# A change to a kernel

A Trainium2 kernel in raw Bass. Each change is traced through the code before it is run; then its result is given, and at the end why.

## The inputs

From the reference program:

~~~python
D_MODEL = 1024
BATCH = 1
SEQ = 128
DEPTH = 2
DEC_BATCH = 1
DEC_SEQ = 256
PAST_LEN = 128
GRID_W = 64
HEAD_DIM = 64
NA_HEADS = 4
NA_WIN_H = 8
NA_WIN_W = 16
MLA_HEADS = 6
MLA_Q_RANK = 256
MLA_KV_RANK = 128
MLA_NOPE_DIM = 64
MLA_ROPE_DIM = 32
MLA_V_DIM = 64
MLA_QK_DIM = MLA_NOPE_DIM + MLA_ROPE_DIM
SWA_HEADS = 6
SWA_KV_HEADS = 2
SWA_WINDOW = 128
ROPE_BASE = 10000.0
Q_BLOCK = 128
N_EXPERTS = 16
N_EXPERT_GROUPS = 4
EXPERTS_PER_GROUP = N_EXPERTS // N_EXPERT_GROUPS
TOP_K = 2
D_EXPERT = 512
RMS_EPS = 1e-6
N_MOD = 6
NA_IN = 3 * NA_HEADS * HEAD_DIM
MLA_IN = MLA_Q_RANK + MLA_KV_RANK + MLA_ROPE_DIM
SWA_IN = (SWA_HEADS + 2 * SWA_KV_HEADS) * HEAD_DIM
IN_WIDTH = NA_IN + MLA_IN + SWA_IN
MIX_WIDTH = NA_HEADS * HEAD_DIM + MLA_HEADS * MLA_V_DIM + SWA_HEADS * HEAD_DIM
kernel_name = "hybrid_prefix_flow_trunk_step"
~~~

The reference program's inputs, by name, type and shape:

~~~text
x_prompt: float32 [1, 128, 1024]
x_sample: float32 [1, 256, 1024]
c: float32 [1, 1024]
cache_na_k: float32 [1, 2, 128, 4, 64]
cache_na_v: float32 [1, 2, 128, 4, 64]
cache_mla_ckv: float32 [1, 2, 128, 128]
cache_mla_kpe: float32 [1, 2, 128, 32]
cache_swa_k: float32 [1, 2, 128, 2, 64]
cache_swa_v: float32 [1, 2, 128, 2, 64]
c_ctx: float32 [1024]
w_ada: float32 [2, 1024, 6144]
b_ada: float32 [2, 6144]
g_attn: float32 [2, 1024]
w_in: float32 [2, 1024, 1824]
g_mla_q: float32 [2, 256]
w_mla_qb: float32 [2, 256, 576]
g_mla_kv: float32 [2, 128]
w_mla_kvb: float32 [2, 128, 768]
na_rpb: float32 [2, 4, 15, 31]
swa_sink: float32 [2, 6]
w_out: float32 [2, 1024, 1024]
g_ffn: float32 [2, 1024]
w_router: float32 [1024, 16]
b_router: float32 [16]
w_gate: float32 [2, 16, 1024, 512]
w_up: float32 [2, 16, 1024, 512]
w_down: float32 [2, 16, 512, 1024]
g_final: float32 [1024]
~~~

## The kernel

This version passes the check below. Parts that the changes do not touch are left out, as marked.

~~~python
from contextlib import ExitStack
import numpy as np
import concourse.bass as bass
from concourse import mybir
F32 = mybir.dt.float32
F32R = mybir.dt.float32r
BF16 = mybir.dt.bfloat16
I32 = mybir.dt.int32
ALU = mybir.AluOpType
ACT = mybir.ActivationFunctionType
AX = mybir.AxisListType
P = 128
# ... lines 13 to 28 left out
NE, NG, EPG, TOPK = 16, 4, 4, 2
# ... lines 30 to 37 left out
BIG = 2048.0
TW = 2 * GW
DRS = 2 * GR - 1
SLOTS = 6
CW = 4096
N_ADA, N_IN, N_OUT = 12, 4, 2
PASSES = NT
MOE_CH = 3 * NE
# ... lines 46 to 58 left out
LAYER_AT = [0, MOE_AT[0] + MOE_CH]
assert all((a + b) % SLOTS == 0 for a, b in zip(MOE_AT, LAYER_AT)) and LAYER_AT[1] % SLOTS == 0
# ... lines 61 to 70 left out
def constants():
# ... lines 72 to 111 left out
    put("before", np.tile((e[None, :] < e[:, None]).astype(np.float32).reshape(1, 16), (P, 1)))
    put("tokid", i[:, None] + P * np.arange(NT)[None, :] - BIG)
# ... lines 114 to 117 left out
def ada_in_step(i):
    if i % 2 or i // 2 > len(ADA_ATT):
        return []
    k = i // 2
    return [f"A{x}{c}" for x, c in ADA_ATT[k:k + 1]] + ([f"B{x}{c}" for x, c in ADA_ATT[k - 1:k]] if k else [])
# ... lines 123 to 125 left out
def job_order():
    order = ["vecA", "vecB"] + [f"x{t}{h}" for t in range(NT) for h in range(2)]
    for l in range(DEPTH):
# ... lines 129 to 132 left out
        for i in range(NS + LAG_PV):
            if i < NS:
                n.append(f"S{i}")
            n += ENTRY.get(i, [])
            if l == 0:
                n += ada_in_step(i)
            if 0 <= i - LAG_T < NS:
# ... lines 140 to 156 left out
        before = {busy[k] for k in taken if busy[k] is not None}
# ... lines 158 to 164 left out
STEPS = [(pair, t) for pair in PAIR_ORDER for t in range(NT)]
NS = len(STEPS)
# ... lines 167 to 182 left out
def build(nc, A, C_dram, O):
    with ExitStack() as ctx:
        def sb(name, shape, dt=F32):
            return ctx.enter_context(nc.sbuf_tensor(name, shape, dt))
        def both(name, shape):
            with ExitStack() as first:
                plain = first.enter_context(nc.sbuf_tensor(name, shape, F32))
            return plain, sb(name + "_r", shape, F32R)
        def sem(name):
            return ctx.enter_context(nc.semaphore(name))
        ring, ring_r = zip(*(both(f"ring{i}", [P, CW]) for i in range(SLOTS)))
        cst = sb("cst", [P, KEPT_W])
        zT = sb("zT", [P, KT, T])
        hT = sb("hT", [P, KT, T])
        vT = sb("vT", [P, 2, P])
        modT = sb("modT", [P, DEPTH, 48, 2])
        gain = sb("gain", [P, 2, KT, 2])
        sil = sb("sil", [P, 3, 16])
        sil32 = sb("sil32", [P, KT, 32])
        arow = sb("arow", [P, 512])
        identb = sb("identb", [P, P], BF16)
        swab = sb("swab", [P, 2 * TS], BF16)
        sinks = sb("sinks", [P, DEPTH, SH])
        ns = sb("ns", [P, 6, NT])
        st = sb("st", [P, 4, 6, 2])
        nsink = sb("nsink", [P, DEPTH, 3, 2])
        wr = sb("wr", [P, KT, NE])
# ... lines 210 to 217 stand in the diff
        wkvb = sb("wkvb", [P, MH * (ND + VD)])
        WORK = 16384
        work, work_r = both("work", [P, WORK])
        at = [0]
        def carve(n, base=None, src=work):
            if base is not None:
                at[0] = base
            a = at[0]
            at[0] += n
            assert at[0] <= WORK, at[0]
            return src[:, a:a + n]
        def c3(v, a):
            return v.rearrange("p (a b) -> p a b", a=a)
        xrows = c3(carve(NT * D, 0), NT)
        vecs = c3(carve(2 * P), 2)
        swaf = carve(2 * TS)
        qna = c3(carve(2 * T, 0), 2)
        kna = c3(carve(2 * TK), 2)
        vna = c3(carve(4 * NAH * HD), 4)
        kpeT = carve(TK)
        mq = c3(carve(MH * T), MH)
        mk_at = at[0]
        mk = c3(carve(MH * TK), MH)
        mv = c3(carve(4 * MH * VD), 4)
        swq = c3(carve(3 * T), 3)
        swk = carve(TK)
# ... lines 244 to 339 left out
        s_oneh = sem("s_oneh")
        s_slotp = sem("s_slotp")
        s_slot = sem("s_slot")
        s_gcol = sem("s_gcol")
        s_rest = sem("s_rest")
        s_g = [sem(f"s_g{i}") for i in range(2)]
        s_xt = sem("s_xt")
        s_xh = sem("s_xh")
        s_xs = sem("s_xs")
        s_hi = sem("s_hi")
        s_lo = sem("s_lo")
        s_hu = sem("s_hu")
        s_gd = sem("s_gd")
        s_gu = sem("s_gu")
        s_sg = sem("s_sg")
        s_a = sem("s_a")
        s_at = sem("s_at")
        s_ah = sem("s_ah")
        s_as = sem("s_as")
        s_y = sem("s_y")
        s_ys = sem("s_ys")
# ... lines 361 to 364 left out
        s_gf = {(l, p): [sem(f"s_g_{l}{p}{i}") for i in range(2)] for l in range(DEPTH) for p in range(1, PASSES)}
        s_scf = {(l, p): [sem(f"s_sc_{l}{p}{i}") for i in range(2)] for l in range(DEPTH) for p in range(1, PASSES)}
        s_further = sem("s_further")
        s_land = [sem(f"s_land{i}") for i in range(SLOTS)]
        s_land2 = [sem(f"s_landf{i}") for i in range(SLOTS)]
        s_fill = [sem(f"s_fill{b}") for b in range(NB)]
        s_evac = [sem(f"s_evac{b}") for b in range(NB)]
        def wait(eng, s, v):
            if isinstance(v, int) and v <= 0:
                return
            eng.wait_ge(s, v)
# ... lines 376 to 399 left out
                self.n += 1
                ins.then_inc(self.s, 1)
                self.eng.wait_ge(self.s, self.n)
        def landed(l, k):
            slot, n = k % SLOTS, LAYER_AT[l] + k
            more = sum(parts - 1 for l2 in range(l + 1) for name, parts in PARTS.items()
                       for at_ in [STREAM[l2].index(name)] if at_ % SLOTS == slot and LAYER_AT[l2] + at_ <= n)
            return slot, 16 * (n // SLOTS + 1 + more)
        def arrived(eng, l, name):
            slot, v = landed(l, STREAM[l].index(name))
            eng.wait_ge(s_land[slot], v)
            return ring[slot][:]
        def sel(cond):
            return slice(TP, T) if cond == 0 else slice(0, TP)
        def further_passes(eng, most, run, skip, p=1):
            with eng.If(most > P * p):
                run(p)
                if p + 1 < PASSES:
                    further_passes(eng, most, run, skip, p + 1)
            with eng.Else():
                skip(p, PASSES - p)
        block = ctx.enter_context(nc.Block())
        def place(e_half, kind):
            pos = 3 * (1 + e_half) - 1 + kind
            return pos % SLOTS, pos // SLOTS
        def moe_land(l, p, slot, use):
# ... lines 426 to 432 stand in the diff
            if isinstance(e, int) and e in (0, NE):
                return first + (kind if e == 0 else MOE_CH - 1)
            return 3 * e - 1 + kind + first
        def gathers(l, p):
            return (s_g, [l * k for k in G_PASS]) if p == 0 else (s_gf[l, p], [0, 0])
        def scatters(l, p):
            return (s_sc, l * SC_PASS) if p == 0 else (s_scf[l, p], 0)
        def last_reader(l, k):
            kind, *x = STREAM[l][k]
            if kind == "ada":
                return (l, f"A{x[0]}{x[1]}")
            return (l, {"in": ("nak1", "nav2", "swv2", "swq2"), "out": ("op3", "op7")}[kind][x[0]])
        def ring_after_experts(sp, slot, n):
            s, back = ((s_gu, 1), (s_y, 2), (s_gd, 0), (s_gu, 0), (s_y, 1), (s_y, 0))[slot]
            sp.wait_ge(s, n * NE - back)
        wg_d = A["w_gate"].rearrange("l e (p k) n -> l e p (k n)", p=P)
        wu_d = A["w_up"].rearrange("l e (p k) n -> l e p (k n)", p=P)
        wd_d = A["w_down"].rearrange("l e (p k) n -> l e p (k n)", p=P)
        @block.sync
        def _(sp):
            sp.dma_start(cst[:], C_dram[:, 0:KEPT_W]).then_inc(s_const, 16)
            row = 0
            for name, n in (("b_ada", DEPTH * 48), ("g_attn", DEPTH * KT), ("g_ffn", DEPTH * KT)):
                sp.dma_start(vecs[row:row + n, 0, :], A[name].rearrange("l (j p) -> (l j) p", p=P)).then_inc(s_vec, 16)
                row += n
            sp.dma_start(vecs[0:8, 1, :], A["c"].rearrange("o (j p) -> (o j) p", p=P)).then_inc(s_vec, 16)
# ... lines 459 to 465 left out
            def chunk(l, k, parts):
                slot = k % SLOTS
                if k >= SLOTS:
                    is_filled(sp, last_reader(l, k - SLOTS))
                elif l > 0:
                    if k == 4:
                        sp.wait_ge(s_yl[NT - 1], 16 * l)
                    ring_after_experts(sp, slot, PASSES * (l - 1) + 1)
# ... lines 474 to 506 left out
            for l in range(DEPTH):
# ... lines 508 to 518 left out
                def stream(p):
                    n = PASSES * l + p
                    def before(slot):
                        if p == 0:
                            is_filled(sp, last_reader(l, MOE_AT[l] - SLOTS + slot))
# ... lines 524 to 529 left out
                    def step(i, u):
                        e = 2 * i + 1 + u
                        for kind, (w, s, back) in enumerate(((wg_d, s_gd, 1), (wu_d, s_gu, 1), (wd_d, s_y, 2))):
                            slot, use = place(u, kind)
                            if isinstance(i, int) and i == 0 and use == 0:
                                before(slot)
                            elif isinstance(i, int) and i == 0:
                                sp.wait_ge((s_gd, s_gu)[slot], n * NE + 1)
                            else:
                                sp.wait_ge(s, e + n * NE - back)
                            load(l, p, slot, use, w, e - (kind == 2))
                    step(0, 0)
                    step(0, 1)
                    with sp.Fori(1, NE // 2 - 1) as i:
                        step(i, 0)
                        step(i, 1)
                    step(NE // 2 - 1, 0)
                    sp.wait_ge(s_gd, n * NE + NE - 1)
# ... lines 548 to 553 left out
                def skip_streams(p, many):
                    for s in s_land2:
                        wait(sp, s, 16 * (MOE_CH // SLOTS) * ((PASSES - 1) * l + p - 1))
                        for _ in range(many):
                            sp.sem_inc(s, 16 * MOE_CH // SLOTS)
# ... lines 559 to 568 left out
        def _(pe):
# ... lines 570 to 615 left out
            for l in range(DEPTH):
# ... lines 617 to 750 left out
                def turn(i):
                    fill_begin((l, f"T{i}"))
                    b = two_banks((l, f"T{i}"), 512)
                    for s in range(2):
                        pe.wait_ge(s_nrm, 2 * (l * NS + i) + s + 1)
# ... lines 756 to 758 left out
                def values(i):
# ... lines 760 to 764 left out
                    if t == 0:
                        wait(pe, s_o, l * 8 + i // 3 - 1)
# ... lines 767 to 774 left out
                for i in range(NS + LAG_PV):
                    if i < NS:
                        scores(i)
                    entry(i)
                    for j in ada_in_step(i) if l == 0 else []:
                        ada(j)
                    if 0 <= i - LAG_T < NS:
# ... lines 782 to 813 left out
                for j in route[3:5]:
                    ada(j)
                pe.wait_ge(s_mask, l + 1)
                m = rw[:, 4, :].rearrange("p (t e) -> p t e", t=NT)
                b = fill_begin((l, "rank"))
                for t in range(NT):
                    for t2 in range(t):
                        mm(b[:, t * NE:(t + 1) * NE], ones, m[:, t2, :], start=(t2 == 0), stop=False)
                    last = mm(b[:, t * NE:(t + 1) * NE], cv("tri"), m[:, t, :], start=(t == 0), stop=True)
                filled((l, "rank"), last)
                for t in range(NT):
                    last = mm(banks[7][:, 0:NE], ones, m[:, t, :], start=(t == 0), stop=(t == NT - 1))
                last.then_inc(s_counted, 1)
                for j in route[5:]:
                    ada(j)
                for bk in range(NB):
                    pe.wait_ge(s_evac[bk], sum(JOB[j][0] == bk for j in LIST[:LIST.index((l, "y00") if l else (1, BETWEEN[0]))]))
                def experts(p):
                    n = PASSES * l + p
                    for q in range(NG):
                        pe.wait_ge(s_oneh, n * NG + q + 1)
                        for t in range(NT):
                            for e in range(EPG):
                                c = e * 4
                                last = mm(bS[q][:, c:c + 4], onehot[:, q % 2, t, e, :], vals[:, t, q * EPG + e, :],
                                          start=(t == 0 and e == 0), stop=(t == NT - 1), skip_group_check=True)
# ... lines 840 to 846 stand in the diff
                    def product(outs, x_hi, x_lo, slot, m, done):
                        nk = CW // 512 // len(outs)
                        hi, lo = (w.rearrange("p (k b n) -> p k b n", k=nk, n=512) for w in (w_hi[:, slot % 2, :], ring_r[slot][:]))
                        pe.wait_ge(s_hi, m + 1)
                        for half, b in enumerate(outs):
                            for k in range(nk):
                                mm(b[:], x_hi[:, k, :], hi[:, k, half, :], start=(k == 0), stop=False)
                                last = mm(b[:], x_lo[:, k, :], hi[:, k, half, :], start=False, stop=False)
                        last.then_inc(s_hu, 1)
                        pe.wait_ge(s_lo, m + 1)
                        for half, b in enumerate(outs):
                            for k in range(nk):
# ... lines 859 to 865 stand in the diff
                    def down(e, slot):
                        pe.wait_ge(s_as, n * NE + e + 1)
                        wait(pe, s_ys, n * NE + e)
                        product(bY, aT_hi, aT_lo, slot, chunk_no(l, p, e + 1, 2), s_y)
                    def turn_a(e):
                        pe.wait_ge(s_a, n * NE + e + 1)
                        for k in range(4):
                            last = turn_(bA[:, k * P:(k + 1) * P], sa[:, k::4], ident)
                        last.then_inc(s_at, 1)
                    g0, g1 = gathers(l, p)[1]
                    tokens(0, 0, g0 + 16)
                    pe.wait_ge(s_slot, NG * n + 3)
                    gate_up(0, (0, 1))
# ... lines 879 to 888 stand in the diff
                    step(0, 1)
# ... lines 890 to 908 stand in the diff
                        pe.wait_ge(s_ys, done * NE)
                    ada(j, 1)
                pe.wait_ge(s_ys, done * NE)
                for t in range(NT):
                    pe.wait_ge(s_ysum, l * NT + t + 1)
                    for h in range(2):
                        turn4((l, f"y{t}{h}"), lambda k: yl[:, t, 0, (4 * h + k) * P:(4 * h + k + 1) * P])
                    if t:
                        for h in range(2):
                            piece_sums(l + 1, t - 1, h)
                    for j in BETWEEN_ROWS if (l, t) == (0, 0) else []:
                        ada(j, 1)
                for h in range(2):
                    piece_sums(l + 1, NT - 1, h)
                for j in BETWEEN_SUMS if l == 0 else []:
                    ada(j, 1)
            spread("nfb", roots_before(DEPTH, 0) + 1)
            for h in range(2):
                if h == 0:
                    pe.wait_ge(s_hv, 4 * norm_no(DEPTH, 0) + 1)
                else:
                    read_out(pe, "nfb")
                for t in range(NT):
                    turn4(f"fo{t}{h}", lambda k: hT[:, 4 * h + k, t * P:(t + 1) * P])
        @block.scalar
        def _(act):
# ... lines 935 to 972 left out
            for l in range(DEPTH):
# ... lines 974 to 1023 left out
                def exps(i):
                    pair, t = STEPS[i]
                    n = P if t == 0 else T
                    r = i % 4
                    if i >= 3:
                        is_filled(act, (l, f"T{i - 3}"))
                    if i == 0:
                        is_filled(act, (l, "mq5"))
                    if i == 1:
                        act.wait_ge(s_qkv, 3 * (l + 1))
                        is_filled(act, (l, "rows1"))
                    if i == 2:
                        act.wait_ge(s_kpr, l + 1)
                        is_filled(act, (l, "rows2"))
                    act.wait_ge(s_max, l * NS + i + 1)
                    take(act, (l, f"S{i}"))
                    b = two_banks((l, f"S{i}"), n)
                    for s in range(2):
                        ins = A_(pr[(2 * i + s) % 6][:, 0:n], b[:, s], ACT.Exp, bias=st[:, r, 0, s:s + 1],
                                 accum_out=st[:, r, 1, s:s + 1])
                    evac((l, f"S{i}"), ins)
                    if pair >= 5:
                        A_(st[:, r, 3, :], st[:, r, 2, :], ACT.Exp).then_inc(s_snk, 1)
                def turned(i):
                    n = P if STEPS[i][1] == 0 else T
                    if i >= 2:
                        act.wait_ge(s_pv, l * NS + i - 1)
                    take(act, (l, f"T{i}"))
# ... lines 1052 to 1062 stand in the diff
                    ada_row(l, j)
                modulate(l, 1)
                if l + 1 < DEPTH:
                    act.wait_ge(s_bmw, 16 * (l + 2))
                copy((l, "router"), rlog, T)
                read_out(act, (l, "routerT"))
                A_(rw[:, 0, :], rw[:, 0, :], ACT.Exp, scale=-1.0).then_inc(s_rexp, 1)
                for t in range(NT):
                    copy((l, f"hr{t}0"), hrow[t][:, 0:512], 512)
                    copy((l, f"hr{t}1"), hrow[t][:, 512:1024], 512)
                    read_out(act, (l, f"hr{t}1"))
                    act.dma_start(hscr[t * P:(t + 1) * P, :], hrow[t]).then_inc(s_hscr, 16)
                for j in route[3:]:
                    ada_row(l, j)
                def experts(p):
                    n = PASSES * l + p
                    def upper(e, kind, slot, i=0, use=0):
                        m = chunk_no(l, p, e, kind)
                        s, v = moe_land(l, p, slot, use)
                        act.wait_ge(s, v + 16 * i)
                        if not (isinstance(e, int) and e == 0):
                            act.wait_ge(s_hu, m - 1)
# ... lines 1085 to 1091 stand in the diff
                    def silu(e):
                        act.wait_ge(s_gd, n * NE + e + 1)
                        wait(act, s_at, n * NE + e)
                        A_(sa, bG[:], ACT.Silu).then_inc(s_sg, 1)
                    def turned_upper(e):
                        act.wait_ge(s_at, n * NE + e + 1)
                        wait(act, s_y, n * NE + e)
                        A_(aT_hi, bA[:].rearrange("p (k s) -> p k s", k=4), ACT.Copy).then_inc(s_ah, 1)
                    def rows_out(e, par, stored):
                        act.wait_ge(s_y, n * NE + e + 1)
                        wait(act, scatters(l, p)[0][par], stored)
                        A_(ysb[:, par, 0:512], bY[0][:], ACT.Copy)
                        A_(ysb[:, par, 512:1024], bY[1][:], ACT.Copy).then_inc(s_ys, 1)
                    wait(act, s_y, n * NE)
                    upper(0, 0, 0)
                    upper(0, 1, 1)
                    tokens_upper(0)
                    upper(1, 0, place(0, 0)[0], 0, place(0, 0)[1])
                    silu(0)
                    tokens_upper(1)
                    upper(1, 1, place(0, 1)[0], 0, place(0, 1)[1])
                    turned_upper(0)
                    def step(i, u, last=False):
                        e = 2 * i + 1 + u
                        slot, use = place(u, 2)
                        upper(e, 2, slot, i, use)
                        silu(e)
# ... lines 1119 to 1128 stand in the diff
                    step(0, 1)
                    with act.Fori(1, NE // 2 - 1) as i:
# ... lines 1131 to 1144 stand in the diff
                act.wait_ge(s_sc[1], (l + 1) * SC_PASS)
                act.wait_ge(s_further, (PASSES - 1) * (l + 1))
                for t in range(NT):
                    act.dma_start(yl[:, t], yscr.rearrange("(k t p) d -> t p k d", k=TOPK, p=P)[t]).then_inc(s_yl[t], 16)
                for j in BETWEEN_LAST + BETWEEN_ROWS if l == 0 else []:
                    ada_row(1, j)
            piece_squares(lambda t, h: (DEPTH - 1, f"y{t}{h}"))
            for t in range(NT):
                copy(f"fo{t}0", xrows[:, t, 0:512], 512)
        @block.vector
        def _(v):
            tt, ts, stt, tc = (nc.vector.tensor_tensor, nc.vector.tensor_scalar, nc.vector.scalar_tensor_tensor,
                               nc.vector.tensor_copy)
            chain = Chain(v, s_chainv)
            v.wait_ge(s_const, 16)
            tc(identb[:], ident)
            v.wait_ge(s_swaf, 16)
            tc(swab[:], swaf)
            for name, i, n in (("vecA", 0, P), ("vecB", 1, 30)):
                b = take(v, name)
                evac(name, tc(vT[:, i, 0:n], b[:, 0:n]))
            read_out(v, "vecB")
            tc(sil[:, 0, :], vT[:, 1, 0:16]).then_inc(s_silx, 1)
            v.wait_ge(s_silx, 2)
            chain(ts(sil[:, 2, :], sil[:, 1, :], 1.0, None, ALU.add))
            chain(nc.vector.reciprocal(sil[:, 1, :], sil[:, 2, :]))
# ... lines 1171 to 1178 left out
            def rsqrt(j, nfeat):
# ... lines 1180 to 1191 left out
                chain(ts(ns[:, 4, :].bitcast(I32), x.bitcast(I32), 1, None, ALU.logical_shift_right))
                ts(xh, x, -0.5, None, ALU.mult)
                chain(ts(y.bitcast(I32), ns[:, 4, :].bitcast(I32), -1.0, 1597463007.0, ALU.mult, ALU.add))
# ... lines 1195 to 1242 left out
            for l in range(DEPTH):
# ... lines 1244 to 1336 left out
                def out(nth):
# ... lines 1338 to 1340 left out
                    v.wait_ge(s_pv, l * NS + 3 * (nth + 1))
                    tc(hT[:, pair, :], bO[nth % 2][:, 0:T]).then_inc(s_o, 1)
                for i in range(NS + LAG_PV + 1):
                    if i < NS:
                        top(i)
                    if 1 <= i <= NS:
                        norm(i - 1)
                    for j in ada_in_step(i) if l == 0 else []:
# ... lines 1349 to 1397 left out
                beaten(R[3], R[5], NT * NG)
                chain(ts(R[5], R[5], TOPK - 0.5, None, ALU.is_lt))
                chain(tt(R[6], R[3], R[5], ALU.mult))
                chain(nc.vector.tensor_reduce(R[7][:, 0:NT * NG], g4(R[6]), AX.X, ALU.add))
                beaten(R[7][:, 0:NT * NG], R[8][:, 0:NT * NG], NT)
                chain(ts(R[8][:, 0:NT * NG], R[8][:, 0:NT * NG], 0.5, None, ALU.is_lt))
                tt(g4(R[4]), g4(R[5]), R[8][:, 0:NT * NG].unsqueeze(2).to_broadcast([P, NT * NG, EPG]), ALU.mult)\
# ... lines 1405 to 1414 left out
                chain(tt(cmp1, spread4(R[4], "i"), before.unsqueeze(1).to_broadcast([P, NT * NG, EPG, EPG]), ALU.mult))
# ... lines 1416 to 1425 left out
                def experts(p):
                    n = PASSES * l + p
                    if p:
                        ts(rank, rank, -float(P), None, ALU.add).then_inc(s_rest, 1)
                        v.wait_ge(s_rest, (PASSES - 1) * l + p)
                        v.wait_ge(s_y, n * NE)
                        for k in range(2):
                            v.wait_ge(gathers(l, p - 1)[0][k], gathers(l, p - 1)[1][k] + G_PASS[k])
                            v.wait_ge(scatters(l, p - 1)[0][k], scatters(l, p - 1)[1] + SC_PASS)
                    rk = te(rank)
                    def slots(q):
                        v.wait_ge(s_slotp, NG * n + q + 1)
                        sl = bS[q][:, 0:4 * EPG].rearrange("p (e c) -> p e c", c=4)
                        c = slice(EPG * q, EPG * (q + 1))
                        ts(idxg[:, c], sl[:, :, 0], BIG, None, ALU.add)
                        ts(idxs[:, c], sl[:, :, 1], BIG, None, ALU.add)
                        nc.vector.tensor_reduce(gsl[:, c], sl[:, :, 2:4], AX.X, ALU.add).then_inc(s_slot, 1)
                    for q in range(NG):
                        if q >= 2:
                            slots(q - 2)
                        for t in range(NT):
                            ins = tt(onehot[:, q % 2, t], cv("iota").unsqueeze(1).to_broadcast([P, EPG, P]),
                                     rk[:, t, q * EPG:(q + 1) * EPG].unsqueeze(2).to_broadcast([P, EPG, P]), ALU.is_equal)
                        ins.then_inc(s_oneh, 1)
                    slots(NG - 2)
                    def rest(e, kind, slot):
                        m = chunk_no(l, p, e, kind)
# ... lines 1453 to 1459 stand in the diff
                        ins.then_inc(s_xs, 1)
                    def activate(e, par):
                        tc(gcol[:, par:par + 1], gsl[:, e:e + 1] if isinstance(e, int) else gsl[:, bass.ds(e, 1)]).then_inc(s_gcol, 1)
                        v.wait_ge(s_gcol, n * NE + e + 1)
                        v.wait_ge(s_gu, n * NE + e + 1)
                        v.wait_ge(s_sg, n * NE + e + 1)
                        stt(sa, bU[:], gcol[:, par:par + 1], sa, ALU.mult, ALU.mult).then_inc(s_a, 1)
                    def turned_rest(e):
                        v.wait_ge(s_ah, n * NE + e + 1)
                        tt(aT_lo, bA[:].rearrange("p (k s) -> p k s", k=4), aT_hi.bitcast(F32), ALU.subtract).then_inc(s_as, 1)
                    rest(0, 0, 0)
                    slots(NG - 1)
                    tokens_rest(0)
                    if p == 0:
                        v.wait_ge(s_counted, l + 1)
                        chain(nc.vector.tensor_reduce(cnt[:, 0:1], banks[7][:, 0:NE], AX.X, ALU.max))
                        tc(cnti[:, 0:1], cnt[:, 0:1]).then_inc(s_cnt, 1)
                    v.wait_ge(s_slot, NG * (n + 1))
                    rest(0, 1, 1)
                    activate(0, 0)
                    tokens_rest(1)
                    rest(1, 0, place(0, 0)[0])
                    turned_rest(0)
                    rest(1, 1, place(0, 1)[0])
                    def step(i, u, last=False):
# ... lines 1485 to 1493 stand in the diff
                    step(0, 0)
                    step(0, 1)
                    with v.Fori(1, NE // 2 - 1) as i:
# ... lines 1497 to 1509 stand in the diff
                def add_rows(t):
                    v.wait_ge(s_yl[t], 16 * (l + 1))
                    tt(yl[:, t, 0, :], yl[:, t, 0, :], yl[:, t, 1, :], ALU.add).then_inc(s_ysum, 1)
                for j in BETWEEN_LAST if l == 0 else []:
                    ada(1, j)
                add_rows(0)
                for t in range(NT):
                    cond = 1 if t == 0 else 0
                    for h in range(2):
                        if h and t + 1 < NT:
                            add_rows(t + 1)
                            for j in BETWEEN_ROWS if (l, t) == (0, 0) else []:
                                ada(1, j)
                        b = take(v, (l, f"y{t}{h}"))
                        for k in range(4):
                            x = zT[:, 4 * h + k, t * P:(t + 1) * P]
                            ins = stt(x, b[:, k * P:(k + 1) * P], modT[:, l, 40 + 4 * h + k, cond:cond + 1], x, ALU.mult, ALU.add)
                        evac((l, f"y{t}{h}"), ins)
                read_out(v, (l, "y21"))
            rsqrt((DEPTH, 0), D)
            normalise_last("nfb")
            for t in range(NT):
                b = take(v, f"fo{t}1")
                evac(f"fo{t}1", tc(xrows[:, t, 512:1024], b[:]))
        @block.gpsimd
        def _(g):
# ... lines 1536 to 1542 stand in the diff
            g.dma_start(brt[:], A["b_router"].rearrange("(o e) -> o e", o=1).to_broadcast([P, NE])).then_inc(s_bs, 16)
            g.dma_start(wr[:], A["w_router"].rearrange("(k p) e -> p k e", p=P)).then_inc(s_bs, 16)
            for i in range(DEPTH * NAH):
                g.dma_start(bpad[DRS * i:DRS * (i + 1), GW - NWW:GW + NWW - 1],
                            A["na_rpb"][i // NAH, i % NAH, NWH - GR:NWH + GR - 1, :]).then_inc(s_bp, 16)
            g.wait_ge(s_bp, 16 * DEPTH * NAH)
            def masked_bias(l):
                for qr in range(GR):
                    for h in range(NAH):
                        src = bass.AP(bscr.tensor, ((l * NAH + h) * DRS + GR - 1 - qr) * GW * TW + GW - 1,
                                      [[TW - 1, GW], [GW * TW, GR], [1, GW]])
                        dst = bm_made[GW * (qr % 2):GW * (qr % 2 + 1), NAH * (qr // 2) + h, :]
                        g.dma_start(dst.rearrange("p (r c) -> p r c", r=GR), src).then_inc(s_bmd, 16)
                g.wait_ge(s_bmd, 16 * GR * NAH * (l + 1))
                b3 = bm_made.rearrange("p h (r c) -> p (h r) c", c=GW)
                nc.gpsimd.tensor_tensor(b3, b3, cv("colmask").unsqueeze(1).to_broadcast([P, 2 * NAH * GR, GW]), ALU.add)\
                    .then_inc(s_masked, 1)
                g.wait_ge(s_masked, l + 1)
                g.dma_start(bmscr[:, l, :], bm_made.rearrange("p h n -> p (h n)")).then_inc(s_bmw, 16)
                g.wait_ge(s_bmw, 16 * (l + 1))
            for l in range(DEPTH):
                is_filled(g, (0, "cq0") if l == 0 else (l - 1, "y21"))
                if l == 0:
                    read_out(g, "vecB")
                chain(nc.gpsimd.memset(ckp[:, 0:ND], 0.0))
                for dst, src in ((cnk, A["cache_na_k"][0, l].rearrange("t h d -> t (h d)")), (cck, A["cache_mla_ckv"][0, l]),
# ... lines 1569 to 1573 left out
                g.dma_start(wkvb[:], A["w_mla_kvb"][l]).then_inc(s_lat, 16)
                if l == 0:
                    nrow = DEPTH * NAH * DRS
                    g.dma_start(bscr.rearrange("r (q c) -> r q c", q=GW), bpad[0:nrow, :].unsqueeze(1).to_broadcast([nrow, GW, TW]))\
                        .then_inc(s_bscr, 16)
                    g.wait_ge(s_bscr, 16)
                    masked_bias(0)
                read_out(g, (l, "cache2"))
                g.dma_start(bm.rearrange("p h n -> p (h n)"), bmscr[:, l, :]).then_inc(s_bm, 16)
                g.wait_ge(s_kr, l + 1)
                nc.gpsimd.tensor_copy(mk[ND:QKD, :, :], kpeT[ND:QKD, :].unsqueeze(1).to_broadcast([RD, MH, TK])).then_inc(s_kpr, 1)
                read_out(g, (l, "rows2"))
                for name, src in (("new_na_k", rows_o[:, 0:2 * P]), ("new_mla_ckv", rows_o[:, 2 * P:3 * P]),
                                  ("new_swa_k", rows_o[:, 3 * P:4 * P]), ("new_mla_kpe", rows_o[:, 4 * P:4 * P + RD]),
                                  ("new_na_v", vna[:, 0, :]), ("new_swa_v", swv[:, 0, :])):
                    dst = O[name][0, l]
                    if len(dst.shape) == 3:
                        dst = dst.rearrange("t h d -> t (h d)")
                    g.dma_start(dst, src).then_inc(s_store, 16)
                g.wait_ge(s_bs, 16 * 4)
                g.wait_ge(s_o, 8 * (l + 1))
                nc.gpsimd.memset(wr32[:, :, NE:32], 0.0).then_inc(s_wr, 1)
                nc.gpsimd.tensor_copy(wr32[:, :, 0:NE], wr[:]).then_inc(s_wr, 1)
                if l + 1 < DEPTH:
                    masked_bias(l + 1)
                g.wait_ge(s_hscr, 16 * NT * (l + 1))
# ... lines 1600 to 1608 stand in the diff
                        if e < 2:
                            continue
                        g.wait_ge(s_ys, n * NE + e - 1)
                        g.indirect_dma_start(yscr, bass.IndirectOffsetOnAxis(ap=idxs[:, e - 2:e - 1], axis=0), ysb[:, e % 2, :], None,
                                             bounds_check=bound_y, oob_is_err=False).then_inc(scatters(l, p)[0][e % 2], 16)
                experts(0)
                g.wait_ge(s_cnt, l + 1)
                most = g.value_load(cnti[0:1, 0:1], min_val=0, max_val=T)
                def experts_and_scatters(p):
                    experts(p)
                    for k in range(2):
                        g.wait_ge(gathers(l, p)[0][k], G_PASS[k])
                        g.wait_ge(scatters(l, p)[0][k], SC_PASS)
                    g.sem_inc(s_further, 1)
                further_passes(g, most, experts_and_scatters, lambda p, many: g.sem_inc(s_further, many))
INS = ["x_prompt", "x_sample", "c", "cache_na_k", "cache_na_v", "cache_mla_ckv", "cache_mla_kpe", "cache_swa_k",
       "cache_swa_v", "c_ctx", "w_ada", "b_ada", "g_attn", "w_in", "g_mla_q", "w_mla_qb", "g_mla_kv", "w_mla_kvb", "na_rpb",
       "swa_sink", "w_out", "g_ffn", "w_router", "b_router", "w_gate", "w_up", "w_down", "g_final"]
OUTS = [("y_prompt", (1, TP, D)), ("y_sample", (1, TS, D)), ("new_na_k", (1, DEPTH, TP, NAH, HD)),
        ("new_na_v", (1, DEPTH, TP, NAH, HD)), ("new_mla_ckv", (1, DEPTH, TP, KR)), ("new_mla_kpe", (1, DEPTH, TP, RD)),
        ("new_swa_k", (1, DEPTH, TP, SKV, HD)), ("new_swa_v", (1, DEPTH, TP, SKV, HD))]
def kernel(**inputs):
    import numpy as _np
    import concourse.bacc as _bacc
    from concourse import mybir as _mybir
    from concourse.bass_utils import run_bass_kernel_spmd as _run
# ... lines 1635 to 1646 left out
~~~

## The check

Each version is built for the chip and then run in the instruction-level simulator with its race detector on. The run must end, and the outputs must be finite and agree with the reference within bounds. A version can fail by a data race, a semaphore race, a deadlock, NaN or inf, wrong values, a read of memory that it has not written, or a refusal by the build. The simulator fills memory that was never written with NaN and refuses most reads of bytes that still belong to an earlier tile.

## Change 1, to the kernel above

~~~diff
--- before.py
+++ after.py
@@ -210,8 +210,8 @@
         brt = sb("brt", [P, NE])
         cnt = sb("cnt", [P, 4])
         cnti = sb("cnti", [P, 2], I32)
-        idxg = sb("idxg", [P, NE + 1], I32)
-        idxs = sb("idxs", [P, NE + 1], I32)
+        idxg = sb("idxg", [P, NE], I32)
+        idxs = sb("idxs", [P, NE], I32)
         gsl = sb("gsl", [P, NE])
         gcol = sb("gcol", [P, 2])
         wqb = sb("wqb", [P, 2, MH * QKD])
@@ -426,7 +426,7 @@
             if p == 0:
                 return s_land[slot], landed(l, MOE_AT[l] + SLOTS * use + slot)[1]
             return s_land2[slot], 16 * ((MOE_CH // SLOTS) * ((PASSES - 1) * l + p - 1) + use + 1)
-        G_PASS = (16 * (NE // 2 + 1), 16 * (NE // 2))
+        G_PASS = (16 * (NE // 2), 16 * (NE // 2))
         SC_PASS = 16 * (NE // 2)
         def chunk_no(l, p, e, kind):
             first = MOE_CH * (PASSES * l + p)
@@ -840,7 +840,7 @@
                         last.then_inc(s_slotp, 1)
                     def tokens(e, par, land):
                         pe.wait_ge(gathers(l, p)[0][par], land)
-                        wait(pe, s_xs, n * (NE + 1) + e)
+                        wait(pe, s_xs, n * NE + e)
                         for k in range(KT):
                             last = turn_(bX[k // 4][:, (k % 4) * P:(k % 4 + 1) * P], grow[:, par, k::KT], ident)
                         last.then_inc(s_xt, 1)
@@ -859,7 +859,7 @@
                                 last = mm(b[:], x_hi[:, k, :], lo[:, k, half, :], start=False, stop=(k == nk - 1))
                         last.then_inc(done, 1)
                     def gate_up(e, slots):
-                        pe.wait_ge(s_xs, n * (NE + 1) + e + 1)
+                        pe.wait_ge(s_xs, n * NE + e + 1)
                         wait(pe, s_a, n * NE + e)
                         product([bG], xs_hi, xs_lo, slots[0], chunk_no(l, p, e, 0), s_gd)
                         product([bU], xs_hi, xs_lo, slots[1], chunk_no(l, p, e, 1), s_gu)
@@ -879,10 +879,11 @@
                     tokens(1, 1, g1 + 16)
                     pe.wait_ge(s_slot, NG * (n + 1))
                     turn_a(0)
-                    def step(i, u):
+                    def step(i, u, last=False):
                         e = 2 * i + 1 + u
                         gate_up(e, [place(u, kind)[0] for kind in range(2)])
-                        tokens(e + 1, u, (g0 if u == 0 else g1) + 16 * i + 32)
+                        if not last:
+                            tokens(e + 1, u, (g0 if u == 0 else g1) + 16 * i + 32)
                         down(e - 1, place(u, 2)[0])
                         turn_a(e)
                     step(0, 0)
@@ -890,19 +891,19 @@
                     with pe.Fori(1, NE // 2 - 1) as i:
                         step(i, 0)
                         step(i, 1)
-                    step(NE // 2 - 1, 0)
+                    step(NE // 2 - 1, 0, last=True)
                     down(NE - 1, SLOTS - 1)
                 experts(0)
                 pe.wait_ge(s_cnt, l + 1)
                 most = pe.value_load(cnti[0:1, 0:1], min_val=0, max_val=T)
                 def skip_experts(p, many):
                     pe.wait_ge(s_y, NE * (PASSES * l + p))
-                    for s, k in ((s_slotp, NG), (s_xt, NE + 1), (s_hu, MOE_CH), (s_gd, NE), (s_gu, NE), (s_at, NE),
+                    for s, k in ((s_slotp, NG), (s_xt, NE), (s_hu, MOE_CH), (s_gd, NE), (s_gu, NE), (s_at, NE),
                                  (s_y, NE)):
                         pe.sem_inc(s, many * k)
                 further_passes(pe, most, experts, skip_experts)
                 done = PASSES * (l + 1)
-                pe.wait_ge(s_xs, done * (NE + 1))
+                pe.wait_ge(s_xs, done * NE)
                 pe.wait_ge(s_as, done * NE)
                 for j in BETWEEN_LAST if l == 0 else []:
                     if JOB[1, j][0] == 5:
@@ -1052,11 +1053,14 @@
                     evac((l, f"T{i}"), A_(pt[i % 2][:, :, 0:n], two_banks((l, f"T{i}"), n), ACT.Copy))
                 for i in range(NS + LAG_T):
                     entry(i)
-                    for j in ada_in_step(i) if l == 0 else []:
+                    pieces = ada_in_step(i) if l == 0 else []
+                    if pieces and i < NS:
+                        exps(i)
+                    for j in pieces:
                         ada_row(l, j)
                     if i >= LAG_T:
                         turned(i - LAG_T)
-                    if i < NS:
+                    if i < NS and not pieces:
                         exps(i)
                 squares_behind_out(l)
                 for j in route[0:3]:
@@ -1085,7 +1089,7 @@
                             act.wait_ge(s_lo, m - 1)
                         A_(w_hi[:, slot % 2, :], ring[slot][:], ACT.Copy).then_inc(s_hi, 1)
                     def tokens_upper(e):
-                        act.wait_ge(s_xt, n * (NE + 1) + e + 1)
+                        act.wait_ge(s_xt, n * NE + e + 1)
                         wait(act, s_gu, n * NE + e)
                         A_(xs_hi[:, 0:4, :], bX[0][:].rearrange("p (k s) -> p k s", k=4), ACT.Copy)
                         A_(xs_hi[:, 4:8, :], bX[1][:].rearrange("p (k s) -> p k s", k=4), ACT.Copy).then_inc(s_xh, 1)
@@ -1119,10 +1123,11 @@
                         if not last:
                             slot, use = place(1 - u, 0)
                             upper(e + 1, 0, slot, i + u, use)
-                        tokens_upper(e + 1)
-                        if not last:
+                            tokens_upper(e + 1)
                             slot, use = place(1 - u, 1)
                             upper(e + 1, 1, slot, i + u, use)
+                        else:
+                            upper(NE, 2, SLOTS - 1, 0, NE // 2 - 1)
                         rows_out(e - 1, u, scatters(l, p)[1] + 16 * i)
                         turned_upper(e)
                     step(0, 0)
@@ -1131,14 +1136,13 @@
                         step(i, 0)
                         step(i, 1)
                     step(NE // 2 - 1, 0, last=True)
-                    upper(NE, 2, SLOTS - 1, 0, NE // 2 - 1)
                     rows_out(NE - 1, 1, scatters(l, p)[1] + SC_PASS - 16)
                 experts(0)
                 act.wait_ge(s_cnt, l + 1)
                 most = act.value_load(cnti[0:1, 0:1], min_val=0, max_val=T)
                 def skip_experts(p, many):
                     act.wait_ge(s_ys, NE * (PASSES * l + p))
-                    for s, k in ((s_xh, NE + 1), (s_hi, MOE_CH), (s_sg, NE), (s_ah, NE), (s_ys, NE)):
+                    for s, k in ((s_xh, NE), (s_hi, MOE_CH), (s_sg, NE), (s_ah, NE), (s_ys, NE)):
                         act.sem_inc(s, many * k)
                 further_passes(act, most, experts, skip_experts)
                 act.wait_ge(s_sc[0], (l + 1) * SC_PASS)
@@ -1453,7 +1457,7 @@
                         v.wait_ge(s_hi, m + 1)
                         tt(ring_r[slot][:], ring[slot][:], w_hi[:, slot % 2, :].bitcast(F32), ALU.subtract).then_inc(s_lo, 1)
                     def tokens_rest(e):
-                        v.wait_ge(s_xh, n * (NE + 1) + e + 1)
+                        v.wait_ge(s_xh, n * NE + e + 1)
                         for h in range(2):
                             ins = tt(xs_lo[:, 4 * h:4 * h + 4, :], bX[h][:].rearrange("p (k s) -> p k s", k=4),
                                      xs_hi[:, 4 * h:4 * h + 4, :].bitcast(F32), ALU.subtract)
@@ -1485,9 +1489,11 @@
                         e = 2 * i + 1 + u
                         rest(e, 2, place(u, 2)[0])
                         activate(e, 1 - u)
-                        tokens_rest(e + 1)
                         if not last:
+                            tokens_rest(e + 1)
                             rest(e + 1, 0, place(1 - u, 0)[0])
+                        else:
+                            rest(NE, 2, SLOTS - 1)
                         turned_rest(e)
                         if not last:
                             rest(e + 1, 1, place(1 - u, 1)[0])
@@ -1497,13 +1503,12 @@
                         step(i, 0)
                         step(i, 1)
                     step(NE // 2 - 1, 0, last=True)
-                    rest(NE, 2, SLOTS - 1)
                 experts(0)
                 v.wait_ge(s_cnt, l + 1)
                 most = v.value_load(cnti[0:1, 0:1], min_val=0, max_val=T)
                 def skip_experts(p, many):
                     v.wait_ge(s_lo, MOE_CH * (PASSES * l + p))
-                    for s, k in ((s_rest, 1), (s_oneh, NG), (s_slot, NG), (s_gcol, NE), (s_xs, NE + 1), (s_lo, MOE_CH),
+                    for s, k in ((s_rest, 1), (s_oneh, NG), (s_slot, NG), (s_gcol, NE), (s_xs, NE), (s_lo, MOE_CH),
                                  (s_a, NE), (s_as, NE)):
                         v.sem_inc(s, many * k)
                 further_passes(v, most, experts, skip_experts)
@@ -1536,7 +1541,6 @@
             g.dma_start(swaf, C_dram[:, KEPT_W:CONST_W]).then_inc(s_swaf, 16)
             bound_h, bound_y = g.to_reg(T - 1), g.to_reg(TOPK * T - 1)
             chain = Chain(g, s_chainp)
-            nc.gpsimd.memset(idxg[:, NE:NE + 1], int(BIG))
             chain(nc.gpsimd.memset(bpad, 0.0))
             for l in range(DEPTH):
                 g.dma_start(sinks[:, l, :], A["swa_sink"][l:l + 1, :].to_broadcast([P, SH])).then_inc(s_bs, 16)
@@ -1600,9 +1604,9 @@
                 def experts(p):
                     n = PASSES * l + p
                     for e in range(-2, NE + 2):
-                        if e + 2 <= NE:
+                        if e + 2 < NE:
                             g.wait_ge(s_slot, NG * n + min((e + 2) // EPG, NG - 1) + 1)
-                            wait(g, s_xt, n * (NE + 1) + max(e + 1, 0))
+                            wait(g, s_xt, n * NE + max(e + 1, 0))
                             g.indirect_dma_start(grow[:, e % 2, :], None, hscr,
                                                  bass.IndirectOffsetOnAxis(ap=idxg[:, e + 2:e + 3], axis=0),
                                                  bounds_check=bound_h, oob_is_err=False).then_inc(gathers(l, p)[0][e % 2], 16)
~~~

### Trace

1. The hunks in order.
   - `idxg`, `idxs`: 17 columns become 16.
   - `G_PASS[0]`: 144 becomes 128.
   - PE `tokens`, `gate_up`: the `s_xs` base `n * (NE + 1)` becomes `n * NE`.
   - PE `step` gains `last`, which skips `tokens(16)`. The `s_xt` skip and final `s_xs` wait become NE.
   - ACT attention loop: `exps(i)` goes ahead of `ada_row` on steps with pieces.
   - ACT experts: `s_xt` base; `tokens_upper(16)` dropped; `upper(NE, 2, ...)` moved ahead of `rows_out(14)` and `turned_upper(15)`; `s_xh` skip.
   - DVE experts: `s_xh` base; `tokens_rest(16)` dropped; `rest(NE, 2, SLOTS - 1)` moved ahead of `turned_rest(15)`; `s_xs` skip.
   - GpSimd: the memset of `idxg[:, 16]` removed; gather 16 removed; `s_xt` base.

2. Gather counts. The loop has e from -2 to 17; with `e + 2 < NE` it issues gathers 0 to 15, eight per parity, so 128 on each semaphore. `tokens(0,0,g0+16)` and `tokens(1,1,g1+16)` take the first of each. `step(0,0)` asks 32 for expert 2, the second even gather. At i=3, u=1, e=8: `tokens(9,1)` asks 80, the fifth odd gather (1,3,5,7,9). `step(6,1)` asks 96+32 = 128 for expert 15. Layer 1 starts at `l * 128`. All agree with `G_PASS`, including the waits by DVE and GpSimd.

3. Indices. Does anything still read column 16? The last gather takes `idxg[:, 15:16]` and the last scatter, at e=17, `idxs[:, 15:16]`. Both are written by `slots(3)`. The removed memset had no increment, and `chain` still begins on the `bpad` memset.

4. Token semaphores. One `s_xt`, `s_xh` and `s_xs` now arrives per expert, 16 per pass. Gather 2 (e=0) waits for `n*16+1`, so tokens(0) has left `grow[:,0]`; gather 15 (e=13) waits for `n*16+14`, so tokens(13) has left `grow[:,1]`. Gather 0 of the next pass waits for `n*16`, all tokens of the one before. PE's `tokens(0)` waits `s_xs >= n*16`, by which time ACT and DVE have read `bX`. The skip counts add 16 per pass on all three, matching `pe.wait_ge(s_xs, done * NE)`. That final wait used to imply `activate(15)`; `pe.wait_ge(s_as, done * NE)` still does.

5. Could the moved `upper(NE, 2)` deadlock? Its chunk is 47 of the pass. It wants `s_hu >= 46` and, from the printed wait, `s_lo >= 46`: the hi half of product 45, which is up(15), and the rest of chunk 45. PE runs `gate_up(15)` before `down(14)`, needing `s_a >= 15`, satisfied by the previous step. Chunk 45's rest ends the previous DVE step. The load into slot 5 waits for gate(14), `s_gd >= 15`. Nothing waits for `rows_out(14)`. Then `down(14)` needs only chunk 46's hi and lo, `s_as >= 15` and `s_ys >= 14`. No cycle.

6. `w_hi` and the lo half: chunk 47 uses slot 5, half 1. Chunk 45 sits at `place(0,1)` = slot 3, also half 1. The reads of the hi half by product 45 have ended at `s_hu >= 46`, and DVE's read of it at `s_lo >= 46`. The overwrite is ordered.

7. The attention loop: `exps(i)` waits for `s_max` of step i, S{i} and T{i-3}. On PE scores(i) precede `ada(j)`; on DVE `top(i)` and `norm(i - 1)` precede its `ada`. T{i-3} is filled at PE iteration `i - 3 + LAG_T`. With `LAG_T` at most 2 that is an earlier iteration. `LAG_T` and the bank table are left out, so this stays open without a shown fault.

8. The skip paths. Each `skip_experts` first waits for its engine's own last increment, then adds whole passes by `sem_inc`. PE waits for `s_y`, and its last instruction is `down(15)`, which raises `s_y`. ACT waits for `s_ys`, and its last is still `rows_out(15)`. DVE waits `v.wait_ge(s_lo, MOE_CH * (PASSES * l + p))`. Before the change its last was `rest(NE, 2)`, which raises `s_lo`, so this wait stood behind everything. What is last now?

9. The new last DVE step runs `rest(15,2)`, `activate(15)`, `rest(16,2)`, `turned_rest(15)`; `rest(e + 1, 1, ...)` is under `not last`. So the final engine instruction is the `tt(aT_lo, ...)` that raises `s_as` to `n*16+16`. `s_lo` reaches its 48th count at `rest(16,2)`, one instruction earlier. The skip's wait no longer covers `turned_rest(15)`.

10. Does anything else order it? After `experts(0)` come `v.wait_ge(s_cnt, l + 1)`, satisfied early in the pass, a `value_load` of `cnti`, and the branch. None waits on `s_as`. The Trainium skill, under "Engine vs sequencer instructions" on the PSUM page, states that sequencer semaphore operations wait for prior instructions to be dispatched only, and that an increment on such an instruction can fire while engine work is in flight.

11. The consequence with numbers, l=0, p=1 skipped, many=2: `s_as` is 15 while `turned_rest(15)` runs. The `sem_inc(s_as, 32)` can raise it to 47. PE stands in `down(15)` at `pe.wait_ge(s_as, n * NE + e + 1)` = 16. That wait can be met by the skip's increment instead of the subtraction's, and PE would read `aT_lo` while it is being written. Reaching `else` needs a largest expert count of at most 128 at p=1, or at most 256 at p=2, with T 384. The counts depend on data, but some skip is likely: 768 choices over 16 experts average 48.

12. The other semaphores in that list: `s_a`, `s_xs`, `s_gcol`, `s_slot`, `s_oneh` and `s_rest` are raised before `rest(16,2)`, and `s_lo` last by it, so the `s_lo` wait covers them. Only `s_as` is exposed. When a further pass is run, DVE waits on `s_y` at its start, which transitively includes `turned_rest(15)`; the next skip then meets the same fault.

13. Weighing: the token and gather accounting closes, and chunk 47's move has no cycle. The fault met first is the unordered `sem_inc` on `s_as` against PE's wait in `down(15)`. A detector would likely name the semaphore before the `aT_lo` access that follows. Some doubt remains over how strictly it treats an increment behind engine work on the same queue. Expected: a semaphore race.

Verdict before the run: it fails with a semaphore race (chance of passing: 27 in 100).

### Result

The version failed with a semaphore race.

~~~text
SemaphoreRace: PE (I-2534) waits for semaphore $165 s_as >= 16, which can be met by DVE (I-10097) (incremented it to 16) and also by DVE (I-10490) (incremented it to 48): on hardware the wait may pass after either.
~~~

## Trying a fix

Steps 9 to 11 found it: DVE I-10097 is the last `turned_rest(15)`, raising `s_as` to 16. I-10490 is the skip's increment of 32, to 48, and PE's `down(15)` waits for 16. The skip must also wait for its own engine's `s_as` count.

~~~diff
--- before.py
+++ after.py
@@ -1509,4 +1509,5 @@
                 def skip_experts(p, many):
                     v.wait_ge(s_lo, MOE_CH * (PASSES * l + p))
+                    v.wait_ge(s_as, NE * (PASSES * l + p))
                     for s, k in ((s_rest, 1), (s_oneh, NG), (s_slot, NG), (s_gcol, NE), (s_xs, NE), (s_lo, MOE_CH),
                                  (s_a, NE), (s_as, NE)):
~~~

At l=0, p=1 the added wait asks 16, exactly what the passes run so far supply, so the skip's increment is ordered after the one that PE counts. No cycle appears: `turned_rest(15)` needs `s_ah`, which ACT raises without waiting for the skip. PE's skip stands behind `s_y` and ACT's behind `s_ys`, both still raised last. The remaining risk is a later fault hidden by this one, in layer 1 or in the left-out lines. Chance of passing: 85 in 100.

The patched version passed the check.

The run confirms that the added `s_as` wait removes the reported race and that no other fault in the check stops this version; it was not run on a chip. The patch cures the fault and keeps every hunk. It gives up only the chance for the skip's increments to go ahead of the last subtraction. No other skip list needs mending. No hunk was tested alone, so the attention reordering is proven only with the rest.

## Why change 1 failed

An increment that a wait did not count is safe if it is ordered after that wait, or after the increments that the wait counted. Before the change, `rest(NE, 2, SLOTS - 1)` came after `turned_rest(15)`, so the skip's `s_lo` wait stood behind both. The rule is that of the check; by the dispatch rule in step 10 a chip could also let PE read `aT_lo` too early (not run).

The trace in hindsight. The trace's verdict was right, and steps 9 to 11 decided it. The message shows 48 because it counts 32 on top of 16; the trace's 47 is the other order, 32 on top of 15.

Step 5, "Nothing waits for `rows_out(14)`", is false: `down(15)` waits for `s_ys` of 15, which `rows_out(14)` raises, and so does the Pool scatter for expert 14. No cycle follows, since chunk 47's `upper` needs neither. Step 8, "first waits for its engine's own last increment", is false for DVE; step 9 corrects it.

Step 7 rested on left-out lines; the patched version keeps that reordering and passes the check. The doubt in step 13 about the detector's strictness is settled: it does report an increment behind engine work on the same queue when no wait or drain covers that work, the work raises the same semaphore, and a wait can be met by either increment.

To carry over. When a change reorders instructions ahead of a `sem_inc`, check for each semaphore that it raises, and for each wait that does not count it, that it is still ordered after that wait or after the increments that the wait counts.
